# A change to a kernel

A Trainium2 kernel in Tile. Each change is traced through the code before it is run; then its result is given, and at the end why.

## The inputs

From the reference program:

~~~python
D_MODEL = 1024
BATCH = 1
SEQ = 512
DEPTH = 1
EPS = 1e-6
HG_HEADS = 4
HG_DK = 128
HG_DV = 128
HG_CHUNK = 64
HG_W = HG_HEADS * HG_DK
HG_VW = HG_HEADS * HG_DV
ATT_HEADS = 8
ATT_DH = 64
ATT_W = ATT_HEADS * ATT_DH
IDX_HEADS = 4
IDX_DH = 64
TOPK_MAX = 256
Q_BLOCK = 128
REL_BUCKETS = 32
REL_MAX_DIST = 128
PEER_HEADS = 8
PEER_NKEYS = 128
PEER_EXPERTS = PEER_NKEYS * PEER_NKEYS
PEER_QDIM = 256
PEER_HALF = PEER_QDIM // 2
PEER_TOPK = 16
PEER_TOKEN_BLOCK = 128
IN_SIZES = (HG_W, HG_W, HG_VW, HG_VW, ATT_W, ATT_DH, ATT_DH, IDX_HEADS * IDX_DH, IDX_DH, IDX_HEADS, D_MODEL, D_MODEL)
IN_WIDTH = sum(IN_SIZES)
kernel_name = "hybrid_hgrn2_dsa_peer_block"
_drawn_inputs = setup_inputs
def setup_inputs(seed: int = 0) -> dict:
    key = jax.random.key(seed)
    ks = jax.random.split(key, 20)
    f32 = jnp.float32
    nrm = lambda k, shape, scale: jax.random.normal(k, shape, f32) * scale
    return {
        "x": nrm(ks[0], (BATCH, SEQ, D_MODEL), 1.0),
        "norm_mix": 1.0 + nrm(ks[1], (DEPTH, D_MODEL), 0.02),
        "w_in": nrm(ks[2], (DEPTH, D_MODEL, IN_WIDTH), D_MODEL ** -0.5),
        "hg_lb": nrm(ks[3], (DEPTH + 1, HG_W), 0.1),
        "hg_norm": 1.0 + nrm(ks[4], (DEPTH, HG_HEADS, HG_DV), 0.02),
        "idx_k_norm_g": 1.0 + nrm(ks[5], (DEPTH, IDX_DH), 0.02),
        "idx_k_norm_b": nrm(ks[6], (DEPTH, IDX_DH), 0.01),
        "rel_bias": nrm(ks[7], (REL_BUCKETS, ATT_HEADS), 0.1),
        "w_up_a": nrm(ks[8], (DEPTH, HG_VW, D_MODEL), HG_VW ** -0.5),
        "w_up_b": nrm(ks[9], (DEPTH, ATT_W, D_MODEL), ATT_W ** -0.5),
        "w_out": nrm(ks[10], (DEPTH, D_MODEL, D_MODEL), D_MODEL ** -0.5),
        "norm_ffn": 1.0 + nrm(ks[11], (DEPTH, D_MODEL), 0.02),
        "peer_wq": nrm(ks[12], (DEPTH, D_MODEL, PEER_HEADS * PEER_QDIM), D_MODEL ** -0.5),
        "peer_keys": nrm(ks[13], (DEPTH, 2, PEER_HEADS, PEER_NKEYS, PEER_HALF), PEER_HALF ** -0.5),
        "peer_u": nrm(ks[14], (DEPTH, PEER_EXPERTS, D_MODEL), D_MODEL ** -0.5),
        "peer_v": nrm(ks[15], (DEPTH, PEER_EXPERTS, D_MODEL), PEER_HEADS ** -0.5),
        "norm_final": 1.0 + nrm(ks[16], (D_MODEL,), 0.02),
    }
def setup_inputs(seed=0):
    import zlib
    import numpy as np
    out = dict(_drawn_inputs(seed))
    spreads = {}
    factors = {'hg_lb': 5.051,
     'hg_norm': 10.28,
     'idx_k_norm_g': 173.44,
     'idx_k_norm_b': 200.0,
     'rel_bias': 17.319,
     'norm_final': 23.432,
     'norm_ffn': 9.371}
    for name, (base, spread) in spreads.items():
        noise = np.random.default_rng([zlib.crc32(name.encode()), seed]).standard_normal(out[name].shape)
        drawn = base * np.exp(spread * noise) if base else spread * noise
        out[name] = __import__('jax').numpy.asarray(drawn.astype(out[name].dtype))
    for name, factor in factors.items():
        out[name] = (out[name] * factor).astype(out[name].dtype)
    return out
~~~

## The kernel

This version passes the check below.

~~~python
import math
from contextlib import ExitStack
import numpy as np
import concourse.bass as bass
import concourse.tile as tile
from concourse import mybir
from concourse._compat import with_exitstack
F32 = mybir.dt.float32
F32R = mybir.dt.float32r
F16 = mybir.dt.float16
BF16 = mybir.dt.bfloat16
I32 = mybir.dt.int32
U32 = mybir.dt.uint32
U8 = mybir.dt.uint8
AF = mybir.ActivationFunctionType
OP = mybir.AluOpType
AX = mybir.AxisListType
PSUM = bass.MemoryType.PSUM
DRAM = bass.MemoryType.DRAM
S = 512
D = 1024
NB = 4
P = 128
EPS = 1e-6
NEG = -1.0e30
TAKEN = -3.0e38
HQ, HF, HI, HOG, AQ, AK, AV, IQ, IK, IW, GA, GB = (
    0, 512, 1024, 1536, 2048, 2560, 2624, 2688, 2944, 3008, 3012, 4036)
@with_exitstack
def trunk(ctx, tc, A, out, dbg=None):
    nc = tc.nc
    dve, act, pool, pe, sync = nc.vector, nc.scalar, nc.gpsimd, nc.tensor, nc.sync
    def dump(name, t):
        if dbg is not None and name in dbg:
            sync.dma_start(dbg[name], t)
    consts = ctx.enter_context(tc.tile_pool(name="consts", bufs=1))
    dram = ctx.enter_context(tc.tile_pool(name="dram", bufs=1, space=DRAM))
    def const(name, shape, dt, src, q=None):
        t = consts.tile(shape, dt, name=name)
        (q or act).dma_start(t, src)
        return t
    def bcast_row(name, src, n):
        t = consts.tile([P, n], F32, name=name)
        act.dma_start(t, bass.AP(tensor=src.tensor, offset=src.offset, ap=[[0, P], [1, n]]))
        return t
    half = consts.tile([P, 16], F32, name="half")
    pool.memset(half, -0.5)
    def rstd(pl, ss, n, k):
        ms = pl.tile([P, k], F32, name="rs_ms")
        dve.tensor_scalar(ms, ss, 1.0 / n, EPS, op0=OP.mult, op1=OP.add)
        r = pl.tile([P, k], F32, name="rs_r")
        pool.tensor_tensor(r, ms, half[:, :k], op=OP.pow)
        return r
    def mm3(ps, lhs, rhs, first, last, **kw):
        (lh, ll), (rh, rl) = lhs, rhs
        pe.matmul(ps, lh, rh, start=first, stop=False, **kw)
        pe.matmul(ps, lh, rl, start=False, stop=False, **kw)
        pe.matmul(ps, ll, rh, start=False, stop=last, **kw)
    wst = ctx.enter_context(tc.tile_pool(name="wst", reuse_waits="tile", bufs=2))
    bigs = ExitStack()
    big = bigs.enter_context(tc.tile_pool(name="big", reuse_waits="tile", bufs=1))
    yaT = big.tile([P, 4, S], F32, name="yaT")
    ybT = big.tile([P, 4, S], F32, name="ybT")
    late = ctx.enter_context(tc.tile_pool(name="late", reuse_waits="tile", side="right", bufs=1))
    gate_d = dram.tile([16, P, S], F32, name="gate_d")
    bias_d = dram.tile([P, 8, 640], F32, name="bias_d")
    pas = ExitStack()
    pa = pas.enter_context(tc.tile_pool(name="pa", reuse_waits="tile", bufs=1))
    wk = pas.enter_context(tc.tile_pool(name="wk", reuse_waits="tile", bufs=2))
    pxs = ExitStack()
    px = pxs.enter_context(tc.tile_pool(name="px", reuse_waits="tile", bufs=1))
    eks = ExitStack()
    ek = eks.enter_context(tc.tile_pool(name="ek", reuse_waits="tile", bufs=2))
    pps = ExitStack()
    pp = pps.enter_context(tc.tile_pool(name="pp", reuse_waits="tile", bufs=2, space=PSUM))
    def psum(shape, tag, bufs=2):
        return pp.tile(shape, F32, name="ps_" + tag, bufs=bufs)
    def weight(src, n=1024, q=None):
        raw = wst.tile([P, 1056], F32, name="w_raw", bufs=3)
        (q or sync).dma_start(raw[:, :n], src)
        hi = wst.tile([P, 1056], F32R, name="w_hi")
        act.copy(hi[:, :n], raw[:, :n])
        lo = wst.tile([P, 1056], F32R, name="w_lo")
        pace[0] = dve.tensor_tensor(lo[:, :n], raw[:, :n], hi[:, :n].bitcast(F32), op=OP.subtract)
        return hi[:, :n], lo[:, :n]
    pace = [None]
    def cut(w, c):
        return [z.rearrange("p (c m) -> p c m", c=c) for z in w]
    ident = const("ident", [P, P], F32, A["ident"], act)
    gmix = pa.tile([P, 8], F32, name="gmix")
    act.dma_start(gmix, A["gmix"])
    ones = pa.tile([P, P], F32, name="ones")
    pool.memset(ones, 1.0)
    xnH = px.tile([P, 8, S], F32R, name="xnH")
    xnL = px.tile([P, 8, S], F32R, name="xnL")
    xts = []
    for c in range(8):
        xt = ek.tile([P, S], F32, name="xt", bufs=8)
        sync.dma_start(xt, A["xT"][c])
        xts.append(xt)
        if c == 1:
            w_misc = weight(A["w_misc"], 1056)
    sqp = psum([P, S], "tr")
    for c in range(8):
        xt = xts[c]
        act.activation(xnH[:, c, :], xt, AF.Copy, scale=gmix[:, c:c + 1])
        dve.scalar_tensor_tensor(xnL[:, c, :], xt, gmix[:, c:c + 1], xnH[:, c, :].bitcast(F32), op0=OP.mult,
                                 op1=OP.subtract)
        sq = ek.tile([P, S], F32, name="sq", bufs=3)
        if c % 2:
            pool.tensor_tensor(sq, xt, xt, op=OP.mult)
        else:
            act.activation(sq, xt, AF.Square)
        pe.matmul(sqp, ones, sq, start=(c == 0), stop=(c == 7))
    sqs = ek.tile([P, NB, P], F32, name="sqs", bufs=1)
    act.copy(sqs, sqp.rearrange("p (b t) -> p b t", b=NB))
    ps = psum([P, NB, P], "tr")
    for b in range(NB):
        pe.transpose(ps[:, b, :], sqs[:, b, :], ident)
    rn = pa.tile([P, NB], F32, name="rn")
    dve.tensor_scalar(rn, ps[:, :, 0], 1.0 / D, EPS, op0=OP.mult, op1=OP.add)
    pool.tensor_tensor(rn, rn, half[:, :NB], op=OP.pow)
    rb = px.tile([P, S], F32, name="rb")
    ps = psum([P, NB, P], "tr")
    for b in range(NB):
        pe.matmul(ps[:, b, :], rn[:, b:b + 1].to_broadcast([P, P]), ident, start=True, stop=True)
    act.copy(rb, ps.rearrange("p b t -> p (b t)"))
    hgm = pa.tile([P, 8, P], U8, name="hgm")
    hgf = ek.tile([P, 8, P], F32, name="hgf", bufs=1)
    act.dma_start(hgf, A["hgmask"])
    pool.tensor_copy(hgm, hgf)
    gn = px.tile([P, 512], F32, name="gn")
    act.dma_start(gn, bass.AP(tensor=A["hg_norm"].tensor, offset=A["hg_norm"].offset, ap=[[0, P], [1, 512]]))
    ikgb = pa.tile([P, 2, 64], F32, name="ikgb")
    act.dma_start(ikgb[:, 0, :], bass.AP(tensor=A["ikg"].tensor, offset=A["ikg"].offset, ap=[[0, P], [1, 64]]))
    act.dma_start(ikgb[:, 1, :], bass.AP(tensor=A["ikb"].tensor, offset=A["ikb"].offset, ap=[[0, P], [1, 64]]))
    cmask = pa.tile([P, P], F32, name="cmask")
    act.dma_start(cmask, A["cmask"])
    lbr = pa.tile([P, 2, 4], F32, name="lbr")
    act.dma_start(lbr, A["hg_lb"])
    lbm = pa.tile([P, 4], F32, name="lbm")
    dve.tensor_tensor(lbm, lbr[:, 0, :], lbr[:, 1, :], op=OP.max)
    dve.tensor_tensor(lbr, lbr, lbm[:, None, :].to_broadcast([P, 2, 4]), op=OP.subtract)
    act.activation(lbr, lbr, AF.Exp)
    dve.tensor_tensor(lbm, lbr[:, 0, :], lbr[:, 1, :], op=OP.add)
    dve.reciprocal(lbm, lbm)
    lb = pa.tile([P, 4], F32, name="lb")
    dve.tensor_tensor(lb, lbr[:, 0, :], lbm, op=OP.mult)
    oml = pa.tile([P, 4], F32, name="oml")
    dve.tensor_scalar(oml, lb, -1.0, 1.0, op0=OP.mult, op1=OP.add)
    buck = ek.tile([32, 640], F32, name="buck", bufs=1)
    act.dma_start(buck, A["buck"])
    relb = ek.tile([32, 8], F32, name="relb", bufs=1)
    act.dma_start(relb, A["rel_bias"])
    brow = px.tile([8, 640], F32, name="brow")
    for u0, u1 in ((0, 512), (512, 640)):
        ps = psum([P, 512], "tr")
        pe.matmul(ps[:8, :u1 - u0], relb, buck[:, u0:u1], start=True, stop=True)
        act.copy(brow[:, u0:u1], ps[:8, :u1 - u0])
    dve.memset(brow[:, 512:640], NEG)
    eks.close()
    hks = ExitStack()
    hk = hks.enter_context(tc.tile_pool(name="hk", reuse_waits="tile", bufs=2))
    def proj_T(off, evac, t0=0):
        hi, lo = cut(weight(A["wT_%d" % off]), 8)
        ps = psum([P, S], "mm")
        for c in range(8):
            mm3(ps[:, :S - t0], (hi[:, c, :], lo[:, c, :]), (xnH[:, c, t0:], xnL[:, c, t0:]), c == 0, c == 7)
        evac(ps[:, :S - t0])
    def proj_N(name, evac):
        for g in range(2):
            pss = [psum([P, 2, 256], "mm") for _ in range(2)]
            for k in range(2):
                hi, lo = cut(weight(A["%s_%d_%d" % (name, g, k)]), 4)
                for b in range(NB):
                    bs = slice(b * P, (b + 1) * P)
                    for c in range(4):
                        cc = k * 4 + c
                        mm3(pss[b // 2][:, b % 2, :], (xnH[:, cc, bs], xnL[:, cc, bs]), (hi[:, c, :], lo[:, c, :]),
                            cc == 0 and b % 2 == 0, cc == 7 and b % 2 == 1, skip_group_check=True)
            for q in range(2):
                evac(g, q, pss[q])
    misc = pa.tile([P, NB, 132], F32, name="misc")
    hi, lo = cut(w_misc, 8)
    for b in range(NB):
        ps = psum([P, S], "mm")
        for c in range(8):
            bs = slice(b * P, (b + 1) * P)
            mm3(ps[:, :132], (xnH[:, c, bs], xnL[:, c, bs]), (hi[:, c, :], lo[:, c, :]), c == 0, c == 7)
        act.activation(misc[:, b, :], ps[:, :132], AF.Copy, scale=rn[:, b:b + 1])
    av = misc[:, :, 0:64]
    iw = pa.tile([P, NB, 4], F32, name="iw")
    dve.tensor_scalar(iw, misc[:, :, 128:132], 0.5, None, op0=OP.mult)
    ikc = wk.tile([P, NB, 64], F32, name="t2k", bufs=4)
    iks = hk.tile([P, NB], F32, name="iks", bufs=1)
    ikq = wk.tile([P, NB, 64], F32, name="t2k", bufs=4)
    dve.tensor_reduce(iks, misc[:, :, 64:128], axis=AX.X, op=OP.add)
    dve.tensor_scalar(iks, iks, 1.0 / 64, None, op0=OP.mult)
    dve.tensor_tensor(ikc, misc[:, :, 64:128], iks[:, :, None].to_broadcast([P, NB, 64]), op=OP.subtract)
    dve.tensor_tensor(ikq, ikc, ikc, op=OP.mult)
    iks2 = hk.tile([P, NB], F32, name="iks2", bufs=1)
    dve.tensor_reduce(iks2, ikq, axis=AX.X, op=OP.add)
    ikr = rstd(wk, iks2, 64, NB)
    ikn = wk.tile([P, NB, 2, 64], F32, name="t2k", bufs=4)
    dve.tensor_tensor(ikc, ikc, ikr[:, :, None].to_broadcast([P, NB, 64]), op=OP.mult)
    dve.tensor_tensor(ikc, ikc, ikgb[:, 0:1, :].to_broadcast([P, NB, 64]), op=OP.mult)
    for j in range(2):
        dve.tensor_tensor(ikn[:, :, j, :], ikc, ikgb[:, 1:2, :].to_broadcast([P, NB, 64]), op=OP.add)
    ikT = pa.tile([P, S], F32, name="ikT")
    ps = psum([P, S], "tr")
    for b in range(NB):
        pe.transpose(ps[:, b * P:(b + 1) * P], ikn[:, b].rearrange("p a e -> p (a e)"), ident)
    act.copy(ikT, ps)
    iqT = pa.tile([P, 2, 384], F32, name="iqT")
    for j in range(2):
        proj_T(IQ + j * P, lambda ps, j=j: dve.tensor_tensor(iqT[:, j, :], ps, rb[:, P:], op=OP.mult), t0=P)
    selm = {}
    def select(b):
        n = (b + 1) * P
        sc = wk.tile([P, S], F32, name="isc")[:, :n]
        for j in range(4):
            o = (j % 2) * 64
            ps = psum([P, S], "at", 1)
            pe.matmul(ps[:, :n], iqT[o:o + 64, j // 2, (b - 1) * P:b * P], ikT[o:o + 64, :n], start=True, stop=True)
            rl = wk.tile([P, S], F32, name="t2k", bufs=4)
            act.activation(rl[:, :n], ps[:, :n], AF.Relu, scale=0.125)
            if j == 0:
                dve.tensor_scalar(sc, rl[:, :n], iw[:, b, 0:1], 0.0, op0=OP.mult, op1=OP.add)
            else:
                dve.scalar_tensor_tensor(sc, rl[:, :n], iw[:, b, j:j + 1], sc, op0=OP.mult, op1=OP.add)
        dve.tensor_tensor(sc[:, n - P:], sc[:, n - P:], cmask, op=OP.add)
        for i in range(16):
            mx = wk.tile([P, 8], F32, name="mx")
            dve.max(mx, sc)
            dve.match_replace(sc, mx, sc, TAKEN)
        selm[b] = pa.tile([P, n], BF16, name="selm%d" % b)
        dve.tensor_scalar(selm[b], sc, -2.0e38, NEG, op0=OP.is_gt, op1=OP.mult)
    identb = pa.tile([P, P], BF16, name="identb")
    dve.tensor_copy(identb, ident)
    vv = hk.tile([P, NB, 512], F32, name="vv", bufs=1)
    gs = hk.tile([P, NB, 512], F32, name="gs", bufs=1)
    OFF = {(0, 1): 0, (2, 3): 1, (0, 2): 2, (0, 3): 3, (1, 2): 4, (1, 3): 5}
    def hg_proj(h):
        qt = hk.tile([P, S], F32, name="hq")
        ft = hk.tile([P, S], F32, name="hf")
        kt = hk.tile([P, S], F32, name="hkt")
        qp = hk.tile([P, S], F32, name="hqp")
        def evq(ps):
            sg = wk.tile([P, S], F32, name="t2k", bufs=4)
            dve.tensor_tensor(qt, ps, rb, op=OP.mult)
            act.activation(sg, qt, AF.Sigmoid)
            dve.tensor_tensor(qt, qt, sg, op=OP.mult)
        def evf(ps):
            dve.tensor_tensor(ft, ps, rb, op=OP.mult)
            act.activation(ft, ft, AF.Sigmoid)
            dve.tensor_scalar(ft, ft, oml[:, h:h + 1], lb[:, h:h + 1], op0=OP.mult, op1=OP.add)
            dve.tensor_scalar(kt, ft, -1.0, 1.0, op0=OP.mult, op1=OP.add)
        proj_T(HQ + h * P, evq)
        proj_T(HF + h * P, evf)
        dve.tensor_tensor(qp, qt, ft, op=OP.mult)
        return qt, ft, kt, qp
    def step(kt, qp, tt, T, c, toff):
        n = S // (2 * c)
        Tv = T[:, toff:toff + 2 * n].rearrange("p (n two) -> p n two", two=2)
        kv = kt.rearrange("p (n two c) -> p n two c", two=2, c=c)
        qv = qp.rearrange("p (n two c) -> p n two c", two=2, c=c)
        dve.tensor_tensor(kv[:, :, 0, :], kv[:, :, 0, :], Tv[:, :, 1:2].to_broadcast([P, n, c]), op=OP.mult)
        dve.tensor_tensor(qv[:, :, 1, :], qv[:, :, 1, :], Tv[:, :, 0:1].to_broadcast([P, n, c]), op=OP.mult)
        noff = 0 if c == 1 else toff + 2 * n
        if n > 1:
            dve.tensor_tensor(tt[:, noff:noff + n], Tv[:, :, 0], Tv[:, :, 1], op=OP.mult)
        return tt, noff
    def hg_chain(h, tiles):
        qt, ft, kt, qp = tiles
        tt = hk.tile([P, S], F32, name="htt")
        acc = hk.tile([P, NB, P], F32, name="hacc")
        pool.memset(acc, 0.0)
        ao = hk.tile([P, 6, P], F32, name="hao", bufs=1)
        T, toff = ft, 0
        for l in range(8):
            q = qt if l == 0 else qp
            ps = psum([P, NB, P], "hg")
            for b in range(NB):
                bs = slice(b * P, (b + 1) * P)
                pe.matmul(ps[:, b, :], kt[:, bs], q[:, bs], start=True, stop=True)
            dve.copy_predicated(acc, hgm[:, l:l + 1, :].to_broadcast([P, NB, P]), ps)
            if l > 0:
                T, toff = step(kt, qp, tt, T, 1 << (l - 1), toff)
        ps = psum([P, NB, P], "hg")
        for i, (s, t) in enumerate(((0, 1), (2, 3))):
            pe.matmul(ps[:, i, :], kt[:, s * P:(s + 1) * P], qp[:, t * P:(t + 1) * P], start=True, stop=True)
        act.copy(ao[:, 0:2, :], ps[:, 0:2, :])
        T, toff = step(kt, qp, tt, T, P, toff)
        ps = psum([P, NB, P], "hg")
        for s in range(2):
            pe.matmul(ps[:, 2 * s:2 * s + 2, :], kt[:, s * P:(s + 1) * P], qp[:, 256:], start=True, stop=True)
        act.copy(ao[:, 2:6, :], ps)
        po = psum([P, NB, P], "hg")
        for b in range(NB):
            for s in range(b + 1):
                pe.matmul(po[:, b, :], acc[:, b, :] if s == b else ao[:, OFF[s, b], :],
                          vv[:, s, h * P:(h + 1) * P], start=(s == 0), stop=(s == b))
        o2 = wk.tile([P, NB, P], F32, name="t2k", bufs=4)
        act.activation(o2, po, AF.Square)
        ss = wk.tile([P, NB], F32, name="hss")
        dve.tensor_reduce(ss, o2, axis=AX.X, op=OP.add)
        r = rstd(wk, ss, P, NB)
        dve.tensor_tensor(o2, po, r[:, :, None].to_broadcast([P, NB, P]), op=OP.mult)
        dve.tensor_tensor(o2, o2, gs[:, :, h * P:(h + 1) * P], op=OP.mult)
        ps = psum([P, NB, P], "tr")
        for b in range(NB):
            pe.transpose(ps[:, b, :], o2[:, b, :], ident)
        act.copy(yaT[:, h, :], ps.rearrange("p b t -> p (b t)"))
    def ev_og(g, q, ps):
        sg = wk.tile([P, 2, 256], F32, name="t2k", bufs=4)
        og = wk.tile([P, 2, 256], F32, name="t2k", bufs=4)
        for i in range(2):
            act.activation(og[:, i, :], ps[:, i, :], AF.Copy, scale=rn[:, 2 * q + i:2 * q + i + 1])
        act.activation(sg, og, AF.Sigmoid)
        dve.tensor_tensor(sg, og, sg, op=OP.mult)
        dve.tensor_tensor(gs[:, 2 * q:2 * q + 2, g * 256:g * 256 + 256], sg,
                          gn[:, None, g * 256:g * 256 + 256].to_broadcast([P, 2, 256]), op=OP.mult)
    def gate(m):
        def evg(ps):
            g = wk.tile([P, S], F32, name="t2k", bufs=4)
            dve.tensor_tensor(g, ps, rb, op=OP.mult)
            act.activation(g, g, AF.Sigmoid)
            sync.dma_start(gate_d[m], g)
        proj_T(GA + m * P, evg)
    akT = pa.tile([P, S], F32, name="akT")
    aqT = pa.tile([P, 4, S], F32, name="aqT")
    att = {}
    aks = [None]
    def attend(b, h):
        n = (b + 1) * P
        if h == 0:
            att[b] = psum([P, 8, 64], "yb", 1), wk.tile([P, 8], F32, name="rs")
        py, rs = att[b]
        o = (h % 2) * 64
        bt = aks[0].tile([P, S], F32, name="bt", bufs=3)
        act.dma_start(bt[:, :n], bass.AP(tensor=bias_d.tensor, offset=bias_d.offset + 640 * h + 127 + S - n,
                                         ap=[[8 * 640 - 1, P], [1, n]]))
        ps = psum([P, S], "hg")
        pe.matmul(ps[:, :n], aqT[o:o + 64, h // 2, b * P:(b + 1) * P], akT[o:o + 64, :n], start=True, stop=(b < 1))
        if b >= 1:
            pe.matmul(ps[:, :n], identb, selm[b], start=False, stop=True)
        lg = aks[0].tile([P, S], F32, name="lg", bufs=3)
        mx = wk.tile([P, 1], F32, name="lmx")
        dve.tensor_tensor_reduce(out=lg[:, :n], in0=ps[:, :n], in1=bt[:, :n], scale=1.0, scalar=-3.0e38,
                                 op0=OP.add, op1=OP.max, accum_out=mx)
        dve.tensor_scalar(mx, mx, -1.0, None, op0=OP.mult)
        act.activation(lg[:, :n], lg[:, :n], AF.Exp, bias=mx, accum_out=rs[:, h:h + 1])
        ps = psum([P, NB, P], "tr")
        for s in range(b + 1):
            pe.transpose(ps[:, s, :], lg[:, s * P:(s + 1) * P], ident)
        pt = aks[0].tile([P, NB, P], F32, name="pt", bufs=3)
        act.copy(pt[:, :b + 1, :], ps[:, :b + 1, :])
        for s in range(b + 1):
            pe.matmul(py[:, h, :], pt[:, s, :], av[:, s, :], start=(s == 0), stop=(s == b))
        if h < 7:
            return
        dve.reciprocal(rs, rs)
        yt = wk.tile([P, 8, 64], F32, name="t2k", bufs=4)
        dve.tensor_tensor(yt, py, rs[:, :, None].to_broadcast([P, 8, 64]), op=OP.mult)
        yf = yt.rearrange("p h e -> p (h e)")
        ps = psum([P, NB, P], "tr")
        for c in range(4):
            pe.transpose(ps[:, c, :], yf[:, c * P:(c + 1) * P], ident)
        act.copy(ybT[:, :, b * P:(b + 1) * P], ps)
    select(1)
    def ev_v(g, q, ps):
        for b in (2 * q, 2 * q + 1):
            act.activation(vv[:, b, g * 256:g * 256 + 256], ps[:, b % 2, :], AF.Copy, scale=rn[:, b:b + 1])
    proj_N("w_hi", ev_v)
    h0 = hg_proj(0)
    sync.dma_start(bias_d.rearrange("t h u -> h t u"), brow[:, None, :].to_broadcast([8, P, 640]))
    proj_N("w_hog", ev_og)
    h1 = hg_proj(1)
    hg_chain(0, h0)
    proj_T(AK, lambda ps: dve.tensor_tensor(akT, ps, rb, op=OP.mult))
    for j in range(4):
        proj_T(AQ + j * P, lambda ps, j=j: dve.scalar_tensor_tensor(aqT[:, j, :], ps, 0.125, rb, op0=OP.mult,
                                                                     op1=OP.mult))
    h2 = hg_proj(2)
    hg_chain(1, h1)
    for m in range(0, 2):
        gate(m)
    h3 = hg_proj(3)
    hg_chain(2, h2)
    for m in range(2, 5):
        gate(m)
    hg_chain(3, h3)
    for m in range(5, 8):
        gate(m)
    hks.close()
    akst = ExitStack()
    aks[0] = akst.enter_context(tc.tile_pool(name="ak", reuse_waits="tile", bufs=3))
    select(2)
    for i in range(32):
        if i == 6:
            select(3)
        attend(i // 8, i % 8)
        if i % 4 == 3:
            gate(8 + i // 4)
    akst.close()
    pxs.close()
    pas.close()
    x2 = late.tile([P, NB, D], F32, name="x2")
    gffn = late.tile([P, D], F32, name="gffn")
    gfin = late.tile([P, D], F32, name="gfin")
    for t, n in ((gffn, "norm_ffn"), (gfin, "norm_final")):
        act.dma_start(t, bass.AP(tensor=A[n].tensor, offset=A[n].offset, ap=[[0, P], [1, D]]))
    for b in range(NB):
        act.dma_start(x2[:, b, :], A["x"][b * P:(b + 1) * P, :])
    xf0 = late.tile([P, D], F32, name="xf0")
    eidx = late.tile([P, P], I32, name="eidx")
    gw0 = late.tile([P, P], F32, name="gw0")
    iw12 = late.tile([P, 3, 3, P], F32, name="iw12")
    NT = 3 * P
    xfs = ctx.enter_context(tc.tile_pool(name="xfs", reuse_waits="tile", side="right", bufs=1))
    xfH = xfs.tile([P, 8, S], F32R, name="xfH")
    xfL = xfs.tile([P, 8, S], F32R, name="xfL")
    mps = ExitStack()
    mp = mps.enter_context(tc.tile_pool(name="mp", reuse_waits="tile", side="right", bufs=2))
    yH = mp.tile([P, 8, S], F32R, name="yH", bufs=1)
    yL = mp.tile([P, 8, S], F32R, name="yL", bufs=1)
    hH = mp.tile([P, 8, S], F32R, name="hH", bufs=1)
    hL = mp.tile([P, 8, S], F32R, name="hL", bufs=1)
    for br, y in enumerate((yaT, ybT)):
        for c in range(4):
            k = br * 4 + c
            act.copy(yH[:, k, :], y[:, c, :])
            dve.tensor_tensor(yL[:, k, :], y[:, c, :], yH[:, k, :].bitcast(F32), op=OP.subtract)
    for m in range(8):
        hi, lo = cut(weight(A["w_up"][m]), 8)
        gt = mp.tile([P, 2, S], F32, name="gt")
        act.dma_start(gt, gate_d.rearrange("(two m) p t -> m p two t", two=2)[m])
        for br in range(2):
            ps = psum([P, S], "mm")
            for c in range(4):
                k = br * 4 + c
                mm3(ps, (hi[:, k, :], lo[:, k, :]), (yH[:, k, :], yL[:, k, :]), c == 0, c == 3)
            dve.tensor_tensor(gt[:, br, :], ps, gt[:, br, :], op=OP.mult)
        ht = mp.tile([P, S], F32, name="ht")
        dve.tensor_tensor(ht, gt[:, 0, :], gt[:, 1, :], op=OP.add)
        act.copy(hH[:, m, :], ht)
        dve.tensor_tensor(hL[:, m, :], ht, hH[:, m, :].bitcast(F32), op=OP.subtract)
    for n in range(2):
        wo = [psum([P, 512], "hg") for _ in range(2)] + [psum([P, 512], "mm") for _ in range(2)]
        for k in range(4):
            hi, lo = cut(weight(A["w_out"][n, k]), 2)
            for b in range(NB):
                bs = slice(b * P, (b + 1) * P)
                for c in range(2):
                    cc = k * 2 + c
                    mm3(wo[b], (hH[:, cc, bs], hL[:, cc, bs]), (hi[:, c, :], lo[:, c, :]), cc == 0, cc == 7)
        for b in range(NB):
            xs = x2[:, b, n * 512:(n + 1) * 512]
            dve.tensor_tensor(xs, wo[b], xs, op=OP.add)
    mps.close()
    rks = ExitStack()
    rk = rks.enter_context(tc.tile_pool(name="rk", reuse_waits="tile", side="right", bufs=2))
    iota = rk.tile([P, 17], F32, name="iota", bufs=1)
    act.dma_start(iota, A["iota"][:, :17])
    for b in range(NB):
        xf = xf0 if b == 0 else rk.tile([P, D], F32, name="xf")
        ss = rk.tile([P, 1], F32, name="fss")
        act.activation(xf, x2[:, b, :], AF.Square, accum_out=ss)
        r = rstd(rk, ss, D, 1)
        dve.scalar_tensor_tensor(xf, x2[:, b, :], r, gffn, op0=OP.mult, op1=OP.mult)
        for c4 in range(2):
            ps = psum([P, 4, P], "tr")
            for j in range(4):
                c = c4 * 4 + j
                pe.transpose(ps[:, j, :], xf[:, c * P:(c + 1) * P], ident)
            cs = slice(c4 * 4, c4 * 4 + 4)
            dh = xfH[:, cs, b * P:(b + 1) * P]
            act.copy(dh, ps)
            dve.tensor_tensor(xfL[:, cs, b * P:(b + 1) * P], ps, dh.bitcast(F32), op=OP.subtract)
    def scores(m):
        hi, lo = cut(weight(A["peer_wq"][m]), 8)
        kT = rk.tile([P, P], F32, name="kT")
        act.dma_start(kT, A["keysT"][:, m, :])
        ps = psum([P, S], "mm")
        for c in range(8):
            mm3(ps, (hi[:, c, :], lo[:, c, :]), (xfH[:, c, :], xfL[:, c, :]), c == 0, c == 7)
        qT = rk.tile([P, S], F32, name="qT")
        act.copy(qT, ps)
        ps = psum([P, NB, P], "tr")
        for b in range(NB):
            pe.matmul(ps[:, b, :], qT[:, b * P:(b + 1) * P], kT, start=True, stop=True)
        sc = rk.tile([P, NB, P], F32, name="sc", bufs=6)
        act.copy(sc, ps)
        return sc
    def top16(trip):
        for val, pos, s in trip:
            dve.max(val[:, 0:8], s)
        for val, pos, s in trip:
            dve.max_index(pos[:, 0:8], val[:, 0:8], s)
        for val, pos, s in trip:
            dve.match_replace(s, val[:, 0:8], s, TAKEN)
        for val, pos, s in trip:
            dve.max(val[:, 8:16], s)
        for val, pos, s in trip:
            dve.max_index(pos[:, 8:16], val[:, 8:16], s)
    def picks(h, sc2):
        v1 = rk.tile([P, NB, 2, 16], F32, name="v1")
        ii = rk.tile([P, NB, 2, 16], U32, name="ii")
        for z in range(2):
            top16([(v1[:, b, z, :], ii[:, b, z, :], sc2[z][:, b, :]) for b in range(NB)])
        fi = rk.tile([P, NB, 2, 17], F32, name="fi")
        dve.tensor_copy(fi[:, :, 0, 1:], ii[:, :, 0, :])
        dve.tensor_copy(fi[:, :, 0, 0:1], ii[:, :, 0, 0:1])
        dve.tensor_copy(fi[:, :, 1, :16], ii[:, :, 1, :])
        cand = rk.tile([P, NB, 17, 8], F32, name="cand")
        dve.tensor_tensor(cand[:, :, 0:2, :].rearrange("p i r b -> p i (r b)"), v1[:, :, 1, :],
                          v1[:, :, 0, 0:1].to_broadcast([P, NB, 16]), op=OP.add)
        dve.tensor_tensor(cand[:, :, 2:, :], v1[:, :, 0, 1:, None].to_broadcast([P, NB, 15, 8]),
                          v1[:, :, 1, None, 0:8].to_broadcast([P, NB, 15, 8]), op=OP.add)
        tv = rk.tile([P, NB, 16], F32, name="tv")
        tp = rk.tile([P, NB, 16], U32, name="tp")
        top16([(tv[:, b, :], tp[:, b, :], cand[:, b].rearrange("p r b -> p (r b)")) for b in range(NB)])
        ab = rk.tile([P, 2, NB, 16], U32, name="ab")
        dve.tensor_scalar(ab[:, 0], tp, 3, None, op0=OP.logical_shift_right)
        dve.tensor_scalar(ab[:, 1], tp, 7, None, op0=OP.bitwise_and)
        abf = rk.tile([P, 2, NB, 16], F32, name="abf")
        dve.tensor_copy(abf, ab)
        r1 = rk.tile([P, NB, 16], F32, name="r1")
        dve.tensor_scalar(r1, abf[:, 0], 1.0, 8.0, op0=OP.is_equal, op1=OP.mult)
        dve.tensor_tensor(abf[:, 1], abf[:, 1], r1, op=OP.add)
        e12 = rk.tile([P, 2, NB, 16], F32, name="e12")
        for z in range(2):
            n = 17 - z
            oh = rk.tile([P, NB, 16, 17], F32, name="oh")[:, :, :, :n]
            dve.tensor_tensor(oh, abf[:, z, :, :, None].to_broadcast([P, NB, 16, n]),
                              iota[:, None, None, :n].to_broadcast([P, NB, 16, n]), op=OP.is_equal)
            dve.tensor_tensor(oh, oh, fi[:, :, z, None, :n].to_broadcast([P, NB, 16, n]), op=OP.mult)
            dve.tensor_reduce(e12[:, z], oh, axis=AX.X, op=OP.add)
        nm = rk.tile([P, NB, 16], F32, name="nm")
        dve.tensor_tensor(nm, tv, tv[:, :, 0:1].to_broadcast([P, NB, 16]), op=OP.subtract)
        act.activation(nm, nm, AF.Exp)
        ws = rk.tile([P, NB], F32, name="ws")
        dve.tensor_reduce(ws, nm, axis=AX.X, op=OP.add)
        dve.reciprocal(ws, ws)
        hs = slice(h * 16, (h + 1) * 16)
        dve.scalar_tensor_tensor(eidx[:, hs], e12[:, 0, 0], 128.0, e12[:, 1, 0], op0=OP.mult, op1=OP.add)
        dve.tensor_tensor(gw0[:, hs], nm[:, 0, :], ws[:, 0:1].to_broadcast([P, 16]), op=OP.mult)
        for z in range(2):
            act.copy(iw12[:, :, z, hs], e12[:, z, 1:, :])
        dve.tensor_tensor(iw12[:, :, 2, hs], nm[:, 1:, :], ws[:, 1:, None].to_broadcast([P, 3, 16]), op=OP.mult)
    LEAD = 80
    UPRE = 24
    TG, QJ = 32, 4
    NG = NT // TG
    g_d = dram.tile([NG, P, P, TG], F32, name="g_d")
    h_d = dram.tile([LEAD, P, NT], F32, name="h_d")
    def u_chunk(j, ps):
        hi, lo = cut(weight(A["uT"][j]), 8)
        for c in range(8):
            mm3(ps[:, :NT], (hi[:, c, :], lo[:, c, :]), (xfH[:, c, P:], xfL[:, c, P:]), c == 0, c == 7)
        hgt = wst.tile([P, NT], F32, name="hg", bufs=3)
        act.activation(hgt, ps[:, :NT], AF.Gelu)
        if j < LEAD:
            sync.dma_start(h_d[j], hgt)
        return hgt
    for h in range(8):
        sc2 = [scores(2 * h), scores(2 * h + 1)]
        for j in range(h * UPRE // 8, (h + 1) * UPRE // 8):
            u_chunk(j, psum([P, 512], "hg"))
        picks(h, sc2)
    rks.close()
    bigs.close()
    pps.close()
    up = ctx.enter_context(tc.tile_pool(name="up", reuse_waits="tile", bufs=2, space=PSUM))
    gp = ctx.enter_context(tc.tile_pool(name="gp", reuse_waits="tile", bufs=4))
    wk = ctx.enter_context(tc.tile_pool(name="wk4", reuse_waits="tile", bufs=2))
    hh = wk.tile([P, P], F32, name="hh", bufs=1)
    ah = wk.tile([P, P], F32, name="ah", bufs=1)
    scr = wk.tile([P, D], F32, name="scr", bufs=1)
    def row(tab, k):
        g = gp.tile([P, D], F32, name="row")
        pool.indirect_dma_start(out=g, out_offset=None, in_=A[tab],
                                in_offset=bass.IndirectOffsetOnAxis(ap=eidx[:, k:k + 1], axis=0))
        return g
    def u_row(k):
        dve.tensor_tensor_reduce(out=scr, in0=row("peer_u", k), in1=xf0, scale=1.0, scalar=0.0, op0=OP.mult,
                                 op1=OP.add, accum_out=hh[:, k:k + 1])
        if k == P - 1:
            act.activation(ah, hh, AF.Gelu)
            dve.tensor_tensor(ah, ah, gw0, op=OP.mult)
    def v_row(k):
        if k == 0:
            dve.tensor_scalar(acc, row("peer_v", k), ah[:, k:k + 1], None, op0=OP.mult)
        else:
            dve.scalar_tensor_tensor(acc, row("peer_v", k), ah[:, k:k + 1], acc, op0=OP.mult, op1=OP.add)
    def finish(b, src, wk):
        o = wk.tile([P, D], F32, name="o_fin", bufs=2)
        for n, s in enumerate(src):
            w = D // len(src)
            dve.tensor_tensor(o[:, n * w:(n + 1) * w], s, x2[:, b, n * w:(n + 1) * w], op=OP.add)
        ss = wk.tile([P, 1], F32, name="ss")
        act.activation(scr, o, AF.Square, accum_out=ss)
        r = rstd(wk, ss, D, 1)
        dve.scalar_tensor_tensor(o, o, r, gfin, op0=OP.mult, op1=OP.mult)
        sync.dma_start(out[b * P:(b + 1) * P, :], o)
    with ExitStack() as st:
        gt = st.enter_context(tc.tile_pool(name="gt", reuse_waits="tile", bufs=1))
        gq = st.enter_context(tc.tile_pool(name="gq", reuse_waits="tile", bufs=2))
        gps = st.enter_context(tc.tile_pool(name="gps", reuse_waits="tile", bufs=2, space=PSUM))
        iof = gt.tile([P, P], F32, name="iof")
        act.dma_start(iof, A["iota"])
        io16 = gt.tile([P, P], F16, name="io16")
        dve.tensor_copy(io16, iof)
        TB = 8
        def g_block(b):
            ps = gps.tile([P, 512], F32, name="ps_g")
            for z in range(3):
                pe.transpose(ps[:, z * P:(z + 1) * P], iw12[:, b, z, :], ident)
            i12 = gq.tile([P, 2, P], F16, name="i12")
            act.copy(i12, ps[:, :2 * P].rearrange("p (z t) -> p z t", z=2))
            wt = gq.tile([P, 3, P], F32, name="wt")
            act.activation(wt[:, 2, :], ps[:, 2 * P:3 * P], AF.Copy, scale=16384.0)
            wh = gq.tile([P, P], F16, name="wh")
            act.copy(wh, wt[:, 2, :])
            act.copy(wt[:, 0, :], wh)
            dve.tensor_tensor(wt[:, 1, :], wt[:, 2, :], wt[:, 0, :], op=OP.subtract)
            return i12, wt
        def g_group(b, state, t0):
            i12, wt = state
            if t0 % TG == 0:
                stgs[0] = gt.tile([P, P, TG], F32, name="stg", bufs=3)
            stg = stgs[0]
            o = []
            for z in range(2):
                oz = gq.tile([P, TB, P], F16, name="o%d" % z)
                dve.tensor_tensor(oz, io16[:, None, :].to_broadcast([P, TB, P]),
                                  i12[:, z, t0:t0 + TB, None].to_broadcast([P, TB, P]), op=OP.is_equal)
                o.append(oz)
            ow = gq.tile([P, 2, TB, P], F16, name="ow")
            for k in range(TB):
                act.activation(ow[:, 0, k, :], o[1][:, k, :], AF.Copy, scale=wt[:, 0, t0 + k:t0 + k + 1])
            dve.tensor_tensor(ow[:, 1], o[1], wt[:, 1, t0:t0 + TB, None].to_broadcast([P, TB, P]), op=OP.mult)
            for q in range(TB // 4):
                ps = gps.tile([P, 4, P], F32, name="ps_g")
                for k4 in range(4):
                    k = q * 4 + k4
                    for z in range(2):
                        pe.matmul(ps[:, k4, :], o[0][:, k, :], ow[:, z, k, :], start=(z == 0), stop=(z == 1))
                t4 = t0 % TG + q * 4
                act.copy(stg[:, :, t4:t4 + 4].rearrange("p j t -> p t j"), ps)
        stgs = [None]
        rows = list(range(P))
        work = [(b, t0) for b in range(3) for t0 in range(0, P, TB)]
        state = {}
        for j in range(UPRE, LEAD):
            u_chunk(j, up.tile([P, 512], F32, name="ps_u"))
            for _ in range(len(work) if j == LEAD - 1 else 1):
                if not work:
                    break
                b, t0 = work.pop(0)
                if t0 == 0:
                    state[b] = g_block(b)
                g_group(b, state[b], t0)
                if (t0 + TB) % TG == 0:
                    sync.dma_start(g_d[b * (P // TG) + t0 // TG], stgs[0])
            with tc.issue_after(pace[0].ins):
                u_row(rows.pop(0))
    vt = ctx.enter_context(tc.tile_pool(name="vt", reuse_waits="tile", bufs=2))
    vs = ctx.enter_context(tc.tile_pool(name="vs", reuse_waits="tile", bufs=3))
    vp = ctx.enter_context(tc.tile_pool(name="vp", reuse_waits="tile", bufs=1, space=PSUM))
    acc = vs.tile([P, D], F32, name="acc", bufs=1)
    accs = [[vp.tile([P, 512], F32, name="acc_%d_%d" % (b, n)) for n in range(2)] for b in range(3)]
    v3 = A["peer_v"].rearrange("(i j) d -> i j d", j=P)
    gq_t = [None]
    def v_chunk(j, hgt, first, last):
        raw = vt.tile([P, D], F32, name="v_raw")
        act.dma_start(raw, v3[:, j, :])
        vh = vt.tile([P, D], F32R, name="v_hi")
        act.copy(vh, raw)
        vl = vt.tile([P, D], F32R, name="v_lo")
        pace[0] = dve.tensor_tensor(vl, raw, vh.bitcast(F32), op=OP.subtract)
        if hgt is None:
            hgt = vs.tile([P, NT], F32, name="hgr")
            act.dma_start(hgt, h_d[j])
        if j % QJ == 0:
            gq_t[0] = vs.tile([P, NG, QJ, TG], F32, name="gj", bufs=2)
            act.dma_start(gq_t[0], g_d[:, :, j:j + QJ, :].rearrange("g i j t -> i g j t"))
        gj = vs.tile([P, NT], F32, name="aj")
        dve.scalar_tensor_tensor(gj.rearrange("p (g t) -> p g t", t=TG), gq_t[0][:, :, j % QJ, :], 1.0 / 16384,
                                 hgt.rearrange("p (g t) -> p g t", t=TG), op0=OP.mult, op1=OP.mult)
        aH = vs.tile([P, NT], F32R, name="aH")
        act.copy(aH, gj)
        aL = vs.tile([P, NT], F32R, name="aL")
        dve.tensor_tensor(aL, gj, aH.bitcast(F32), op=OP.subtract)
        for b in range(3):
            bs = slice(b * P, (b + 1) * P)
            for n in range(2):
                ns = slice(n * 512, (n + 1) * 512)
                mm3(accs[b][n], (aH[:, bs], aL[:, bs]), (vh[:, ns], vl[:, ns]), first, last)
    order = list(range(LEAD, P)) + list(range(LEAD))
    vrows = list(range(P))
    nxt = u_chunk(LEAD, up.tile([P, 512], F32, name="ps_u"))
    due = 0
    for q, j in enumerate(order):
        cur, nxt = nxt, None
        if q + 1 < P and order[q + 1] >= LEAD:
            nxt = u_chunk(order[q + 1], up.tile([P, 512], F32, name="ps_u"))
        v_chunk(j, cur, q == 0, q == P - 1)
        due += 2.7 if q < P - LEAD else 1.1
        with tc.issue_after(pace[0].ins):
            while due >= 1:
                due -= 1
                if rows:
                    u_row(rows.pop(0))
                elif vrows:
                    v_row(vrows.pop(0))
    while vrows:
        v_row(vrows.pop(0))
    finish(0, [acc], vs)
    for b in range(3):
        finish(b + 1, accs[b], vs)
def _buckets():
    u = np.arange(640)
    n = np.maximum(511 - u, 0)
    nf = np.maximum(n, 1).astype(np.float32)
    large = 16 + (np.log(nf / np.float32(16)) / np.float32(math.log(128 / 16)) * np.float32(16)).astype(np.int32)
    large = np.minimum(large, 31)
    bk = np.where(n < 16, n, large)
    m = np.zeros((32, 640), np.float32)
    m[bk, u] = 1.0
    return m
def _hgmask():
    s = np.arange(P)[:, None]
    t = np.arange(P)[None, :]
    m = np.zeros((P, 8, P), np.float32)
    m[:, 0, :] = s == t
    for l in range(1, 8):
        c = 1 << (l - 1)
        m[:, l, :] = ((s // c) % 2 == 0) & (t // c == s // c + 1)
    return m
def layouts(i):
    c = np.ascontiguousarray
    w = i["w_in"][0]
    def kc(cols):
        n = cols.shape[1]
        k = cols.shape[0] // P
        return c(cols.reshape(k, P, n).transpose(1, 0, 2).reshape(P, k * n))
    a = {
        "x": c(i["x"][0]),
        "xT": c(i["x"][0].T.reshape(8, P, S)),
        "gmix": c(i["norm_mix"][0].reshape(8, P).T),
        "hg_lb": c(i["hg_lb"].reshape(2, 4, P).transpose(2, 0, 1)),
        "hg_norm": c(i["hg_norm"][0].reshape(512)),
        "ikg": c(i["idx_k_norm_g"][0]),
        "ikb": c(i["idx_k_norm_b"][0]),
        "rel_bias": c(i["rel_bias"]),
        "norm_ffn": c(i["norm_ffn"][0]),
        "norm_final": c(i["norm_final"]),
        "peer_u": c(i["peer_u"][0]),
        "uT": c(i["peer_u"][0].reshape(P, P, 8, P).transpose(1, 3, 2, 0).reshape(P, P, 1024)),
        "peer_v": c(i["peer_v"][0]),
        "keysT": c(i["peer_keys"][0].transpose(3, 1, 0, 2).reshape(P, 16, P)),
        "peer_wq": np.stack([kc(i["peer_wq"][0][:, m * P:(m + 1) * P]) for m in range(16)]),
        "w_up": np.stack([np.concatenate([kc(i[n][0][:, m * P:(m + 1) * P]) for n in ("w_up_a", "w_up_b")], axis=1)
                          for m in range(8)]),
        "w_out": np.stack([np.stack([kc(i["w_out"][0][k * 256:(k + 1) * 256, n * 512:(n + 1) * 512])
                                     for k in range(4)]) for n in range(2)]),
        "w_misc": kc(np.concatenate([w[:, AV:AV + 64], w[:, IK:IK + 64], w[:, IW:IW + 4]], axis=1)),
        "ident": np.eye(P, dtype=np.float32),
        "cmask": np.where(np.arange(P)[None, :] > np.arange(P)[:, None], np.float32(NEG), np.float32(0.0)),
        "hgmask": _hgmask(),
        "buck": _buckets(),
        "iota": np.tile(np.arange(P, dtype=np.float32), (P, 1)),
    }
    for o in ([HQ + k * P for k in range(4)] + [HF + k * P for k in range(4)] + [AQ + k * P for k in range(4)]
              + [IQ, IQ + P] + [GA + k * P for k in range(16)]):
        a["wT_%d" % o] = kc(w[:, o:o + P])
    a["wT_%d" % AK] = kc(np.concatenate([w[:, AK:AK + 64]] * 2, axis=1))
    for n, o in (("w_hi", HI), ("w_hog", HOG)):
        for g in range(2):
            for k in range(2):
                a["%s_%d_%d" % (n, g, k)] = kc(w[k * 512:(k + 1) * 512, o + g * 256:o + (g + 1) * 256])
    return a
def kernel(**inputs):
    import concourse.bacc as _bacc
    from concourse.bass_utils import run_bass_kernel_spmd as _run
    arrays = layouts({k: np.asarray(v) for k, v in inputs.items()})
    nc = _bacc.Bacc("TRN2", target_bir_lowering=False, num_devices=1)
    aps = {n: nc.dram_tensor("in_" + n, a.shape, mybir.dt.from_np(a.dtype), kind="ExternalInput").ap()
           for n, a in arrays.items()}
    out = nc.dram_tensor("out", (S, D), F32, kind="ExternalOutput").ap()
    with tile.TileContext(nc) as tc:
        trunk(tc, aps, out)
    r = _run(nc, [{"in_" + n: a for n, a in arrays.items()}], core_ids=[0])
    return r.results[0]["out"].reshape(1, S, D)
~~~

## The check

Each version is built for the chip and then run in the instruction-level simulator with its race detector on. The run must end, and the outputs must be finite and agree with the reference within bounds. A version can fail by a data race, a semaphore race, a deadlock, NaN or inf, wrong values, a read of memory that it has not written, or a refusal by the build. The simulator fills memory that was never written with NaN and refuses most reads of bytes that still belong to an earlier tile. Tile gives a tile its slot at its first write; tiles of one tag take their slots in the order in which the code first writes them, while other ready work may be reordered; a deadlock over slots is found when the kernel is built. The race detector takes semaphore waits and drains, with what follows from them, as order. Queue order serves between TensorE's matmuls and transposes, except in the row-tile case below; on another engine it does not order a compute instruction's write after an earlier compute instruction's read, whatever the distance. It also counts as data races, when nothing orders them, two engines on one PSUM bank and 32-partition quadrant, reads included; two matmuls from different row tiles of one tiling mode into one bank and quadrant; and two Pool instructions in which different Q7 cores both read or both write the same 16 partitions, the cores being counted from each operand's start partition. A wait on an engine's compute instruction covers its earlier compute instructions. Most reads of SBUF or PSUM bytes last written under another tensor's name are refused, padding included.

## Change 1, to the kernel above

~~~diff
--- before.py
+++ after.py
@@ -77,13 +77,13 @@
         return pp.tile(shape, F32, name="ps_" + tag, bufs=bufs)
     def weight(src, n=1024, q=None):
         raw = wst.tile([P, 1056], F32, name="w_raw", bufs=3)
-        (q or sync).dma_start(raw[:, :n], src)
+        pace[1] = (q or sync).dma_start(raw[:, :n], src)
         hi = wst.tile([P, 1056], F32R, name="w_hi")
         act.copy(hi[:, :n], raw[:, :n])
         lo = wst.tile([P, 1056], F32R, name="w_lo")
         pace[0] = dve.tensor_tensor(lo[:, :n], raw[:, :n], hi[:, :n].bitcast(F32), op=OP.subtract)
         return hi[:, :n], lo[:, :n]
-    pace = [None]
+    pace = [None, None]
     def cut(w, c):
         return [z.rearrange("p (c m) -> p c m", c=c) for z in w]
     ident = const("ident", [P, P], F32, A["ident"], act)
@@ -125,10 +125,6 @@
     for b in range(NB):
         pe.matmul(ps[:, b, :], rn[:, b:b + 1].to_broadcast([P, P]), ident, start=True, stop=True)
     act.copy(rb, ps.rearrange("p b t -> p (b t)"))
-    hgm = pa.tile([P, 8, P], U8, name="hgm")
-    hgf = ek.tile([P, 8, P], F32, name="hgf", bufs=1)
-    act.dma_start(hgf, A["hgmask"])
-    pool.tensor_copy(hgm, hgf)
     gn = px.tile([P, 512], F32, name="gn")
     act.dma_start(gn, bass.AP(tensor=A["hg_norm"].tensor, offset=A["hg_norm"].offset, ap=[[0, P], [1, 512]]))
     ikgb = pa.tile([P, 2, 64], F32, name="ikgb")
@@ -136,6 +132,10 @@
     act.dma_start(ikgb[:, 1, :], bass.AP(tensor=A["ikb"].tensor, offset=A["ikb"].offset, ap=[[0, P], [1, 64]]))
     cmask = pa.tile([P, P], F32, name="cmask")
     act.dma_start(cmask, A["cmask"])
+    hgm = pa.tile([P, 8, P], U8, name="hgm")
+    hgf = ek.tile([P, 8, P], F32, name="hgf", bufs=1)
+    act.dma_start(hgf, A["hgmask"])
+    act.copy(hgm, hgf)
     lbr = pa.tile([P, 2, 4], F32, name="lbr")
     act.dma_start(lbr, A["hg_lb"])
     lbm = pa.tile([P, 4], F32, name="lbm")
@@ -275,7 +275,7 @@
         tt = hk.tile([P, S], F32, name="htt")
         acc = hk.tile([P, NB, P], F32, name="hacc")
         pool.memset(acc, 0.0)
-        ao = hk.tile([P, 6, P], F32, name="hao", bufs=1)
+        ao = hk.tile([P, 6, P], F32, name="hao")
         T, toff = ft, 0
         for l in range(8):
             q = qt if l == 0 else qp
@@ -286,20 +286,24 @@
             dve.copy_predicated(acc, hgm[:, l:l + 1, :].to_broadcast([P, NB, P]), ps)
             if l > 0:
                 T, toff = step(kt, qp, tt, T, 1 << (l - 1), toff)
+            yield
         ps = psum([P, NB, P], "hg")
         for i, (s, t) in enumerate(((0, 1), (2, 3))):
             pe.matmul(ps[:, i, :], kt[:, s * P:(s + 1) * P], qp[:, t * P:(t + 1) * P], start=True, stop=True)
         act.copy(ao[:, 0:2, :], ps[:, 0:2, :])
         T, toff = step(kt, qp, tt, T, P, toff)
+        yield
         ps = psum([P, NB, P], "hg")
         for s in range(2):
             pe.matmul(ps[:, 2 * s:2 * s + 2, :], kt[:, s * P:(s + 1) * P], qp[:, 256:], start=True, stop=True)
         act.copy(ao[:, 2:6, :], ps)
+        yield
         po = psum([P, NB, P], "hg")
         for b in range(NB):
             for s in range(b + 1):
                 pe.matmul(po[:, b, :], acc[:, b, :] if s == b else ao[:, OFF[s, b], :],
                           vv[:, s, h * P:(h + 1) * P], start=(s == 0), stop=(s == b))
+        yield
         o2 = wk.tile([P, NB, P], F32, name="t2k", bufs=4)
         act.activation(o2, po, AF.Square)
         ss = wk.tile([P, NB], F32, name="hss")
@@ -372,25 +376,32 @@
         for b in (2 * q, 2 * q + 1):
             act.activation(vv[:, b, g * 256:g * 256 + 256], ps[:, b % 2, :], AF.Copy, scale=rn[:, b:b + 1])
     proj_N("w_hi", ev_v)
+    def together(*gens):
+        gens = list(gens)
+        while gens:
+            for g in list(gens):
+                if next(g, g) is g:
+                    gens.remove(g)
+    def spread(units, every):
+        for i, u in enumerate(units):
+            for _ in range(every - 1):
+                yield
+            u()
+            yield
     h0 = hg_proj(0)
-    sync.dma_start(bias_d.rearrange("t h u -> h t u"), brow[:, None, :].to_broadcast([8, P, 640]))
     proj_N("w_hog", ev_og)
+    with tc.issue_after(pace[1].ins):
+        sync.dma_start(bias_d.rearrange("t h u -> h t u"), brow[:, None, :].to_broadcast([8, P, 640]))
     h1 = hg_proj(1)
-    hg_chain(0, h0)
-    proj_T(AK, lambda ps: dve.tensor_tensor(akT, ps, rb, op=OP.mult))
-    for j in range(4):
-        proj_T(AQ + j * P, lambda ps, j=j: dve.scalar_tensor_tensor(aqT[:, j, :], ps, 0.125, rb, op0=OP.mult,
-                                                                     op1=OP.mult))
+    def ev_aq(j):
+        return lambda ps: dve.scalar_tensor_tensor(aqT[:, j, :], ps, 0.125, rb, op0=OP.mult, op1=OP.mult)
+    units = [lambda: proj_T(AK, lambda ps: dve.tensor_tensor(akT, ps, rb, op=OP.mult))]
+    units += [lambda j=j: proj_T(AQ + j * P, ev_aq(j)) for j in range(4)]
+    together(hg_chain(0, h0), hg_chain(1, h1), spread(units, 2))
     h2 = hg_proj(2)
-    hg_chain(1, h1)
-    for m in range(0, 2):
-        gate(m)
     h3 = hg_proj(3)
-    hg_chain(2, h2)
-    for m in range(2, 5):
-        gate(m)
-    hg_chain(3, h3)
-    for m in range(5, 8):
+    together(hg_chain(2, h2), hg_chain(3, h3), spread([lambda m=m: gate(m) for m in range(6)], 2))
+    for m in range(6, 8):
         gate(m)
     hks.close()
     akst = ExitStack()
~~~

### Trace

1. The hunks, in order.
   - `weight` stores its load in `pace[1]`, and `pace` becomes `[None, None]`.
   - The `hgm`/`hgf` block moves below `cmask`, and the cast goes from `pool.tensor_copy` to `act.copy(hgm, hgf)`.
   - `hao` loses `bufs=1` and takes the default of `hk`, 2.
   - `hg_chain` gains four `yield` statements: one inside the eight-trip loop and three after it, with `po` (tag `ps_hg`) live across the last.
   - `together` and `spread` are added. The `bias_d` store moves after `proj_N("w_hog", ...)` inside `issue_after(pace[1].ins)`. Chains run in pairs (0,1) and (2,3), mixed with the AK/AQ projections and gates 0 to 5; gates 6 and 7 follow.

2. `pace`: is the list bound, with two entries, before `weight` first runs? The first call is `w_misc = weight(A["w_misc"], 1056)` in the `xt` loop, after `pace = [None, None]`. The later `issue_after(pace[0].ins)` blocks still read index 0, last set by the `lo` subtract or by `vl`. No call passes `q`, so `pace[1]` is always a load on sync.

3. `hgm`: who writes the mask before `copy_predicated` reads it? `act.dma_start(hgf, A["hgmask"])` fills all 1024 floats per partition, then ScalarE writes all 1024 bytes of `hgm`. Both operands are in SBUF, so the PSUM rule on 4-byte writes does not apply. The values are exactly 0 and 1, and an fp32 copy keeps them. `hgf` comes from `ek` and is used before `eks.close()`. `hgm` is in `pa`, open until after attention. The Pool copy fed only this mask, and the dependency is now ScalarE to VectorE on the same tile, which Tile tracks.

4. Generators: does every part of `hg_chain` execute? Each `yield` gives None, so `next(g, g) is g` holds only on exhaustion. A chain yields 8 + 1 + 1 + 1 = 11 times, and its twelfth `next` runs the code from `o2` through `act.copy(yaT[:, h, :], ...)` before ending. `gens.remove` acts on the real list while the loop walks a copy. There is no direct call left: the four chains are all passed to `together`.

5. `spread` with `every=2`: the first `next` yields, the second runs unit 0 and yields. Five units give ten yields, six give twelve, and `together` continues until all are exhausted. The lambdas bind `j=j` and `m=m`; `ev_aq(j)` binds its own `j`. AK and AQ 0 to 3 are all projected before the first `attend`. Gates 0 to 5, then 6 and 7, then `gate(8 + i // 4)` for 8 to 15: all sixteen rows of `gate_d` are written once before `gt` loads them.

6. PSUM slots of `ps_hg`, two banks. Trip l=0: chain 0 takes one bank, its `copy_predicated` reads it, then chain 1 takes the other. At l=1 chain 0 needs the first bank, whose reader was traced already. Middle trip l=4 is the same. After the loop, each of the two `ao` groups finishes its copy before its `yield`.

7. Can `po` held across a `yield` starve the tag? In round 11 chain 0 writes `po` in one bank and chain 1 writes `po` in the other; both wait for nothing but earlier readers. In round 12 chain 0 reads its `po` and asks only for `ps_tr` and `t2k`, then chain 1 does likewise. `spread` uses `ps_mm`, never `ps_hg`. The next request for `ps_hg` comes in the second pair, after both releases. The banks are 2 hg + 2 tr + 2 mm + 1 at + 1 yb = 8, unchanged.

8. SBUF tags under interleaving. Pair (0,1) holds two each of `hq`, `hf`, `hkt`, `hqp`, `htt`, `hacc` and `hao`, with two slots each. With one `hao` slot the second chain would have asked for it while chain 0 still needed it for `po`; the raised count covers this. `h2 = hg_proj(2)` and `h3` take slots after both earlier chains have traced their last reads, so no writer waits on a later reader. `t2k` has four slots; `o2` lives within one generator step, and a gate's `g` is released by its own store.

9. Arithmetic: does mixing two chains change a value? `step` updates `kt`, `qp` and `tt` in place, but each chain has its own three tiles, and `T`, `toff` are locals of the generator. Within a chain the matmul at level l precedes `step` at level l as before. `vv` and `gs` are complete, from `proj_N("w_hi", ...)` and `proj_N("w_hog", ...)`. Each chain writes its own `yaT[:, h, :]`.

10. Space: `hao` grows by 6·128·4 = 3072 bytes per partition. Per-partition sums while `hk` is open:
    - `consts` 576; `wst` 12672 + 8448 + 8448 + 4608 = 34176; `big` 16384.
    - `pa` about 22848; `wk` about 12672.
    - `px` 16384·2 + 2048 + 2048 + 2560 = 39424.
    - `hk` 64 + 16384 + 16384 + 4096 + 4096 + 6144 = 47168.
    - `late`, counted whole, 16384 + 12288 + 1024 + 4608 = 34304.

    The total is 207552. The Trainium skill gives 224 KiB less 16 KiB of descriptor scratch, 212992 bytes. About 5440 remain, so the growth fits even with `late` fully reserved.

11. `bias_d` store: is it still before its readers, and can the added edge close a cycle? `brow` is in `px`, closed only after attention, and is complete after `dve.memset(brow[:, 512:640], NEG)`. The edge runs from the last `w_hog` load to the store, both on sync. That load waits for a `w_raw` slot freed by earlier copies, none depending on `bias_d`. The first reader, `bt` in `attend(0, 0)`, is traced later and gets a dependency through the DRAM tile. The Trainium skill says completion on DMA rings is not FIFO; the semaphore Tile derives from this dependency supplies the order, not the edge.

12. Races: are there new same-bank pairs or Pool pairs? `pool.memset(acc, 0.0)` for two chains writes two different `hacc` slots, all operands starting at partition 0, so each core keeps its own 16 partitions. Simultaneous chains put TensorE in one `ps_hg` bank and VectorE or ScalarE in the other. Reuse of a bank is ordered through the tile's release. The matmuls of the chains span 128 partitions, so no row tiles mix there.

13. Weighing. No fault was met. The riskiest new access is each chain's `po` held across a `yield` while the other chain allocates from the same two banks. It closes because round 12 asks only for `ps_tr` and `t2k` before `dve.tensor_tensor(o2, po, ...)` frees the bank. Remaining doubt is the thin SBUF margin of step 10 and the uint8 output of ScalarE. The forecast is a pass.

Verdict before the run: it passes the check (chance of passing: 90 in 100).

### Result

The version passed the check.

## Why change 1 passed

A near version deadlocked:

~~~text
DeadlockException: Deadlock detected!
Tile hacc_1652 (needed by I-1653, InstMemset from kernel.py::277) is waiting for a slot of tag 'hacc' (without tag= or offset=, a tile's tag is its name) of pool 'hk' (bufs=2); all of that tag's slots are held by hacc_1120, hacc_1130.
Tile ps_at_2163 (needed by I-2164, InstMatmult from kernel.py::224) is waiting for a slot of tag 'ps_at' (without tag= or offset=, a tile's tag is its name) of pool 'pp' (bufs=1); all of that tag's slots are held by ps_at_2158.
[cut]
~~~

From that version to this one:

~~~diff
--- before.py
+++ after.py
@@ -276,5 +276,5 @@
         acc = hk.tile([P, NB, P], F32, name="hacc")
         pool.memset(acc, 0.0)
-        ao = hk.tile([P, 6, P], F32, name="hao", bufs=1)
+        ao = hk.tile([P, 6, P], F32, name="hao")
         T, toff = ft, 0
         for l in range(8):
~~~

The two versions differ only in `ao`'s slot count, so that is where the change could most easily break. `ao = hk.tile([P, 6, P], F32, name="hao")` takes the pool's two slots, one per chain run by `together`.

With `bufs=1`, rounds 9 to 11 close a cycle:
- Chain 0's `act.copy(ao[:, 0:2, :], ps[:, 0:2, :])` takes the slot, which is free only after chain 0's `po` matmuls in round 11.
- Chain 1's round 9 copy waits for that slot, so its `ps_hg` bank stays held.
- In round 10 chain 0 uses the other bank. Chain 1's tile then either waits or takes that bank once chain 0's copy frees it; if it takes it, its own copy into `ao` waits for the same slot.
- Chain 0's `po` is a later `ps_hg` tile. Tiles of one tag are first written in code order, so it stands behind chain 1's round 10 tile and gets no bank.

The rule is the check's slot rule applied to the code. The printed message does not name `hao` and is cut. It does show `hacc_1652` waiting on `hacc_1120` and `hacc_1130`, likely the accumulators of chains 0 and 1, which never finished. The `ps_at` wait is likely downstream, through `t2k`, whose `o2` tiles come first.

Before the change one slot sufficed, because `hg_chain(0, h0)` ended before `hg_chain(1, h1)` began.

On a chip. No chip run of this version is shown, and a pass in the simulator leaves that open.

The trace in hindsight. Step 8 decided it: with one `hao` slot the second chain "would have asked for it while chain 0 still needed it for `po`". It did not carry the wait through `ps_hg` to a full cycle, and step 13 ranked `po` above it.

Step 7 is false in "asks only for `ps_tr` and `t2k`", repeated in step 13. Round 12 also asks for `hss`, `rs_ms` and `rs_r`, each with two slots in `wk`, and `ps_tr` is asked for only after `po` has been read; the conclusion about `ps_hg` stands. Step 11 leaves out that a `w_raw` slot is freed only after the VectorE subtract has read it too; that does not depend on `bias_d` either.

Recounting step 10 gives 207552 of about 212,800 bytes, about 5,300 left. The pass settles, for build and simulator, the doubts about space and about the uint8 output of ScalarE.

To carry over. When sequential generators are interleaved, check each single-slot tile held across a yield: follow its last reader through the code order of the other tags, here `ps_hg`, to see whether that reader stands behind the second generator's request.
